# A change to a kernel

A Trainium2 kernel in raw Bass. Each change is traced through the code before it is run; then its result is given, and at the end why.

## The inputs

From the reference program:

~~~python
D_MODEL = 1024
BATCH = 1
SEQ = 128
DEPTH = 2
DEC_BATCH = 1
DEC_SEQ = 512
PAST_LEN = 128
GRID_W = 64
N_HEADS = 8
HEAD_DIM = 64
W_ATT = N_HEADS * HEAD_DIM
NA_ROWS = 8
NA_COLS = 16
NA_SPAN = 2 * NA_COLS
ROPE_BASE = 10000.0
Q_BLOCK = 128
W_CONV = 512
CONV_K = 31
W_POOL = 512
POOL_WINDOWS = (2, 4, 8, 16)
POOL_GROUP = W_POOL // len(POOL_WINDOWS)
W_SGU = 512
SGU_GROUPS = 4
SGU_GROUP_W = W_SGU // SGU_GROUPS
SGU_CHUNK = 128
N_BRANCH = 4
BRANCH_W = 512
N_EXPERTS = 16
EC_CAPACITY = 2
D_EXPERT = 1024
EPS = 1e-6
NEG_INF = -1e30
IN_SIZES = (W_ATT, W_ATT, W_ATT, 2 * W_CONV, W_POOL, W_SGU, W_SGU, N_BRANCH * D_MODEL)
D_IN = sum(IN_SIZES)
IN_SPLITS = tuple(int(s) for s in np.cumsum(IN_SIZES)[:-1])
kernel_name = "hybrid_diffusion_parallel_mixer_step"
_drawn_inputs = setup_inputs
def setup_inputs(seed: int = 0) -> dict:
    key = jax.random.key(seed)
    ks = iter(jax.random.split(key, 40))
    nrm = lambda shape, s: jax.random.normal(next(ks), shape, jnp.float32) * s
    D = D_MODEL
    return {
        'x_prompt': nrm((BATCH, SEQ, D), 1.0),
        'x_sample': nrm((DEC_BATCH, DEC_SEQ, D), 1.0),
        'cache_k': nrm((DEC_BATCH, DEPTH, N_HEADS, PAST_LEN, HEAD_DIM), 1.0),
        'cache_v': nrm((DEC_BATCH, DEPTH, N_HEADS, PAST_LEN, HEAD_DIM), 1.0),
        'c': nrm((DEC_BATCH, D), 1.0),
        'c_ctx': nrm((D,), 1.0),
        'w_ada': nrm((DEPTH, D, 6 * D), 0.5 * D ** -0.5),
        'b_ada': nrm((DEPTH, 6 * D), 0.02),
        'norm1_g': 1.0 + nrm((DEPTH, D), 0.02),
        'w_in': nrm((DEPTH, D, D_IN), D ** -0.5),
        'rpb': nrm((DEPTH, N_HEADS, 2 * NA_ROWS - 1, 2 * NA_COLS - 1), 0.1),
        'conv_w': nrm((DEPTH, CONV_K, W_CONV), CONV_K ** -0.5),
        'conv_b': nrm((DEPTH, W_CONV), 0.02),
        'conv_ln_g': 1.0 + nrm((DEPTH, W_CONV), 0.02),
        'conv_ln_b': nrm((DEPTH, W_CONV), 0.02),
        'pool_w': nrm((DEPTH, len(POOL_WINDOWS), POOL_GROUP, POOL_GROUP), POOL_GROUP ** -0.5),
        'pool_scale': 1.0 + nrm((DEPTH, W_POOL), 0.02),
        'sgu_ln_g': 1.0 + nrm((DEPTH, W_SGU), 0.02),
        'sgu_ln_b': nrm((DEPTH, W_SGU), 0.02),
        'sgu_w': nrm((DEPTH, SGU_GROUPS, SGU_CHUNK, SGU_CHUNK), SGU_CHUNK ** -0.5),
        'sgu_b': 1.0 + nrm((DEPTH, SGU_GROUPS, SGU_CHUNK), 0.02),
        'w_branch': nrm((DEPTH, N_BRANCH, BRANCH_W, D), BRANCH_W ** -0.5),
        'w_out': nrm((DEPTH, D, D), D ** -0.5),
        'norm2_g': 1.0 + nrm((DEPTH, D), 0.02),
        'w_router': nrm((DEPTH, D, N_EXPERTS), D ** -0.5),
        'w1': nrm((DEPTH, N_EXPERTS, D, D_EXPERT), D ** -0.5),
        'w3': nrm((DEPTH, N_EXPERTS, D, D_EXPERT), D ** -0.5),
        'w2': nrm((DEPTH, N_EXPERTS, D_EXPERT, D), D_EXPERT ** -0.5),
        'final_g': 1.0 + nrm((D,), 0.02),
    }
def setup_inputs(seed=0):
    import zlib
    import numpy as np
    out = dict(_drawn_inputs(seed))
    spreads = {}
    factors = {'cache_k': 3.915,
     'cache_v': 3.288,
     'norm1_g': 2.902,
     'rpb': 8.0,
     'conv_b': 7.116,
     'conv_ln_g': 8.0,
     'conv_ln_b': 21.395,
     'pool_scale': 8.0,
     'sgu_ln_g': 8.0,
     'sgu_ln_b': 8.0,
     'sgu_b': 8.0,
     'norm2_g': 6.863,
     'final_g': 7.448}
    for name, (base, spread) in spreads.items():
        noise = np.random.default_rng([zlib.crc32(name.encode()), seed]).standard_normal(out[name].shape)
        drawn = base * np.exp(spread * noise) if base else spread * noise
        out[name] = __import__('jax').numpy.asarray(drawn.astype(out[name].dtype))
    for name, factor in factors.items():
        out[name] = (out[name] * factor).astype(out[name].dtype)
    return out
~~~

## The kernel

This version passes the check below. Parts that the changes do not touch are left out, as marked.

~~~python
from contextlib import ExitStack
import numpy as np
import concourse.bass as bass
from concourse import mybir
F32 = mybir.dt.float32
U32 = mybir.dt.uint32
I32 = mybir.dt.int32
ALU = mybir.AluOpType
ACT = mybir.ActivationFunctionType
AX = mybir.AxisListType.X
P = 128
LAYERS = 2
D = 1024
KC = D // P
LAT, CTX = 512, 128
TOK = LAT + CTX
# ... lines 17 to 20 left out
GRID_W, ROWS, COLS = 64, LAT // 64, 16
BW = 512
BC = BW // P
# ... lines 24 to 30 left out
NE = 16
CAPL, CAPC = 2 * LAT // NE, 2 * CTX // NE
CAP = CAPL + CAPC
HELPED = 48
HALVES = 2 * NE
EPS = 1e-6
NEG = -1e30
SLOTS = 3
# ... lines 39 to 43 left out
WIDE = 48
# ... lines 45 to 55 left out
PAIRED = ("pool", "u", "q", "k", "val")
PROJ = 2 * len(PAIRED)
MIX_ORDER = []
GATE_PAIRS = KC // 2 * 4
HK = KC // 2
for _l in range(LAYERS):
    _order = [("ada", _n) for _n in range(ADA_EARLY[0])] if _l == 0 else []
    for _name in PHASES:
        _n = ada_phase(_l, _name)
        _order += [(_name, 0)] if (_l, _name) != (0, "conv0") else []
        _order += [("ada", _n)] if _n is not None else []
    _order.insert(ADA_EARLY[0] if _l == 0 else 0, ("sums", 0))
    _order += [("pair", _p) for _p in range(GATE_PAIRS)]
    MIX_ORDER.append(_order + [("out", 0), ("out", 1)])
# ... lines 70 to 91 stand in the diff
        if _b[0] in PHASE_SLOT:
            _slot = PHASE_SLOT[_b[0]]
        elif _b[0] == "ada":
            _slot = ada_slot(_l, _b[1])
        else:
            _slot = SUM_SLOT if _b[0] == "sums" or _b == ("out", 0) else PAIR_SLOTS[_l][0 if _b[0] == "out" else _b[1] % 2]
        take(_slot, _l, _b)
# ... lines 99 to 107 stand in the diff
    return k // 2 + 1 if (l, norm) == (0, 0) else 4 + 2 * l + norm
SQUARES = [("in", 0), ("conv", 0), ("mix", 0), ("in", 1), ("conv", 1), ("mix", 1), ("in", 2)]
SQ_AT, ADD_AT, NORM_AT = {}, {}, {}
_sq = _add = _norm = 0
for _key in SQUARES:
    SQ_AT[_key], ADD_AT[_key] = _sq, _add
    _later = _key[0] == "in" and _key[1]
    _sq += 0 if _later else BC if _key[0] == "conv" else KC
    _add += 0 if _later else 3 if _key[0] == "conv" else KC - 1
    if _key[0] != "conv":
        NORM_AT[_key] = _norm
        _norm += 1
PER_LAYER = dict(
    x_stored=16, x_back=16, params_in=16, cache_in=32, pads_zero=1,
    tile_done=13, conv_sig=8, conv_in=8, pool_in=8, u_ready=4, zv_ready=5, q_in=8, k_in=8, v_in=8,
    conv_summed=1, conv_mean=1, conv_centred=8, conv_var=1, conv_norm=6, conv_ready=4,
    pool_d=4, poolw_done=4, pool_ready=8, sgu_norm=5, sgu_mixed=4, sgu_ready=4, turned=8, roped=8,
    v_turned=5, v_tok=5, prob_pad=1, bias_built=24,
    s_done=20, s_ready=40, p_exp=40, p_norm=40, p_turned=40, pt_ready=40, o_done=20, o_ready=8,
    h_sum=4, h_third=1, sum_ready=104, gate_step=182, gate_copy=104, gate_sum=104, gate_sig=32, br_done=8, br_terms=12, br_sums=48, br_step=84, br_copy=48, br_sum=48, br_read=32, br_used=24, out_done=8, ctx_out_done=2, x_mixed=8, xc_mixed=2, ctx_squared=2, ctx_norm_sum=1, ctx_var=1, ctx_root=1, xc_norm=1, hc_act=4, hc_pool=4,
    logits=2, logit_rows=2, logit_turned=2, logit_sub=2, aff_exp=2, aff_ready=2, aff_turned=2, aff_copied=2,
    gates_laid=1,
    xs_first=3, xs_parked=15, xs_ready=15, a_done=32, b_done=32, b_used=32, sil_ready=32, act_ready=32,
    gates_wide=1, index_ready=9, y_done=32, y_copied=33, y_scaled=32, y_added=15, y_helped=1, x_ready=2, sq_act=5, sq_dve=3, sq_pool=1, sq_sum=1)
def _layout(parts):
    at, out = 0, {}
# ... lines 134 to 137 left out
PAR, NPAR = _layout([("b_ada", 48), ("g1", KC), ("g2", KC), ("conv_b", BC), ("conv_g", BC),
                     ("conv_beta", BC), ("pool_scale", BC), ("conv_w", BC * TAPS), ("router", KC * NE),
# ... lines 140 to 147 left out
def step_kernel(nc, a):
    with ExitStack() as ctx:
        def sb(name, n):
            return ctx.enter_context(nc.sbuf_tensor(name, [P, n], F32))
        def sem(name):
            return ctx.enter_context(nc.semaphore(name))
        ring = sb("ring", SLOTS * 4096)
        region_x = sb("region_x", KC * TOK)
        hT = sb("hT", KC * TOK)
        region_m = sb("region_m", KC * TOK)
        region_b = sb("region_b", 3 * BC * TOK + BC * 656)
        region_r = sb("region_r", 7168)
        params = sb("params", NPAR)
        consts = sb("consts", NCON)
        sq = sb("sq", 2 * 656)
        sig = sb("sig", 2 * TOK)
        rstd = sb("rstd", 656)
        mod = sb("mod", 96)
# ... lines 166 to 171 stand in the diff
        def con(name, n):
            return consts[:, CON[name]:CON[name] + n]
        x = region_m[:, :].rearrange("p (k t) -> p k t", k=KC)
        h = hT[:, :].rearrange("p (k t) -> p k t", k=KC)
        ones, ident, perm = con("ones", P), con("ident", P), con("perm", P)
        cosT, sinT = con("cos", LAT), con("sin", LAT)
        mod3 = mod[:, :].rearrange("p (c g) -> p c g", g=2)
        msc = mscale[:, :].rearrange("p (n k g) -> p n k g", n=2, g=2)
        sq2 = sq[:, :].rearrange("p (b t) -> p b t", b=2)
        sig2 = sig[:, :].rearrange("p (b t) -> p b t", b=2)
        br_att = region_b[:, 0:2560].rearrange("p (c t) -> p c t", c=BC)
        br_pool = region_b[:, 2560:5120].rearrange("p (c t) -> p c t", c=BC)
        br_sgu = region_b[:, 5120:7680].rearrange("p (c t) -> p c t", c=BC)
        br_conv = region_b[:, 7680:7680 + BC * 656].rearrange("p (c t) -> p c t", c=BC)
        YP = CPAD + LAT + CPAD + CTX + CPAD
        ypad = region_b[:, 0:BC * YP].rearrange("p (b t) -> p b t", b=BC)
        vT = br_att
        first_block = region_x[:, 1024:5120]
        ada_row = region_x[:, 0:1024].rearrange("p (b n) -> p b n", b=2)
        ada_row_next = region_x[:, 4096:5120].rearrange("p (b n) -> p b n", b=2)
        mod_next = sig[:, 0:96].rearrange("p (c g) -> p c g", g=2)
        ada_part = small[:, 80:112].rearrange("p (m g c) -> p m g c", m=4, g=4)
        zp = region_r[:, 0:4 * PLEN].rearrange("p (c t) -> p c t", c=BC)
        zp_flat = region_r[:, 0:4 * PLEN]
        psum_a = region_r[:, 4 * PLEN:5 * PLEN]
        psum_b = region_r[:, 5 * PLEN:6 * PLEN]
# ... lines 198 to 200 left out
        k_rot = region_r[:, 0:2048].rearrange("p (c t) -> p c t", c=PAIRS)
        val = region_r[:, 2048:4608].rearrange("p (t c) -> p t c", t=TT)
        ck = region_r[:, 4608:5120].rearrange("p (c t) -> p c t", c=PAIRS)
        cv = region_r[:, 5120:5632]
        bias_m = region_r[:, 5632:7168].rearrange("p (b v s) -> p b v s", b=2, v=3)
        bias_w = rstd[:, 0:ROWS * WIDE].rearrange("p (r s) -> p r s", r=ROWS)
# ... lines 207 to 210 left out
        h_sums = ring[:, SUM_SLOT * 4096:SUM_SLOT * 4096 + 3 * HK * HALF].rearrange("p (s k t) -> p s k t", s=3, k=HK)
# ... lines 212 to 216 left out
        br_terms = region_b[:, 2560:4480].rearrange("p (s k t) -> p s k t", s=3, k=BK)
        branch = [region_b[:, 4480:5120], params[:, PAR["sgu_g"] + TOK:PAR["sgu_g"] + 2 * TOK]]
# ... lines 219 to 228 left out
        proj_sums = [region_x[:, 1024 + b * 512:1024 + (b + 1) * 512].rearrange("p (k n) -> p k n", k=HK) for b in range(3)]
# ... lines 230 to 233 left out
        def proj_block(l, q):
            return BLOCK_AT[l][PAIRED[q // 2], 0]
        def proj_weights(l, q):
            at = SLOT_OF[proj_block(l, q)] * 4096
            return ring[:, at:at + 4096].rearrange("p (k n) -> p k n", k=KC)[:, :, q % 2 * 2 * P:(q % 2 + 1) * 2 * P]
        def pair_weights(l, p):
            at = PAIR_SLOTS[l][p % 2] * 4096
            return ring[:, at:at + 2048].rearrange("p (k n) -> p k n", k=KC), \
                ring[:, at + 2048:at + 3072].rearrange("p (k n) -> p k n", k=BC)
        gv = region_x[:, 2560:5120].rearrange("p (t c) -> p t c", t=TT)
        mixed = region_x[:, 1920:2560]
        ctx_sq = sig[:, 128:128 + KC * CTX].rearrange("p (k t) -> p k t", k=KC)
        nmax, rsum, rinv = small[:, 0:2], small[:, 2:4], small[:, 4:6]
        stats6 = small[:, 8:38].rearrange("p (t s) -> p t s", t=TT)
        stats2 = small[:, 38:48].rearrange("p (t s) -> p t s", t=TT)
# ... lines 249 to 260 stand in the diff
        GATE_BANKS = [(PS[1][:, 1, 0:6 * CAP], 0, 6), (PS[3][:, 0, 0:6 * CAP], 6, 6), (PS[3][:, 1, 0:4 * CAP], 12, 4)]
        gates_laid = sq[0:NE, 0:NE * CAP].rearrange("p (e c) -> p e c", e=NE)
        x_sq = region_x[:, :].rearrange("p (k t) -> p k t", k=KC)
        logit_flat = region_r[:, 1664:2304]
        affW = region_r[0:NE, 640:1280]
        best = region_r[0:NE, 1280:1280 + CAP]
        aff = rstd[:, 0:80].rearrange("p (t e) -> p t e", t=TT)
        best_raw = region_r[0:NE, 1536:1536 + CAP].bitcast(U32)
        index = region_r[0:NE, 1536:1536 + CAP].bitcast(I32)
        rt_max, rt_sum = small[:, 56:61], small[:, 61:66]
        slot_loaded = [sem(f"slot_loaded{i}") for i in range(len(slots))]
        slot_used = [sem(f"slot_used{i}") for i in range(len(slots))]
        x_in = [sem("x_in0"), sem("x_in1")]
        start_in, mod_in, consts_in, first_in = sem("start_in"), sem("mod_in"), sem("consts_in"), sem("first_in")
        cond_in, cond_ready = sem("cond_in"), sem("cond_ready")
        stored, kv_stored, bias_in = sem("stored"), sem("kv_stored"), sem("bias_in")
        out_ready = sem("out_ready")
        names = """x_stored x_back params_in cache_in dve_step pool_step
            squared square_used norm_sum var_ready root_ready xr_ready h_ready hc_ready ada_rows ada_row_in ada_turned ada_part_in ada_half mod_sum mod_ready
            tile_done conv_sig conv_in pool_in u_ready zv_ready q_in k_in v_in
            pads_zero conv_summed conv_mean conv_centred conv_var conv_norm conv_ready
            pool_d poolw_done pool_ready sgu_norm sgu_mixed sgu_ready turned roped
            v_turned v_tok prob_pad bias_built
            s_done s_ready p_exp p_norm p_turned pt_ready o_done o_ready
            h_sum h_third sum_ready gate_step gate_copy gate_sum gate_sig br_done br_terms br_sums br_step br_copy br_sum br_read br_used out_done ctx_out_done x_mixed xc_mixed ctx_squared ctx_norm_sum ctx_var ctx_root xc_norm hc_act hc_pool
            logits logit_rows logit_turned logit_sub aff_exp aff_ready aff_turned aff_copied
            gates_laid
            xs_first xs_parked xs_ready a_done b_done b_used sil_ready act_ready
            gates_wide index_ready y_done y_copied y_scaled y_added y_helped x_ready sq_act sq_dve sq_pool sq_sum""".split()
        S = {n: sem(n) for n in names}
        block = ctx.enter_context(nc.Block())
        def linker(eng, own):
            n = {}
            def inc(ins, name=own, by=1):
                n[name] = n.get(name, 0) + by
                ins.then_inc(S[name], by)
                return n[name]
            def link(ins, name=own):
                eng.wait_ge(S[name], inc(ins, name))
            return link, inc
        def needs(eng, l):
            def need(name, n):
                eng.wait_ge(S[name], l * PER_LAYER[name] + n)
            return need
# ... lines 305 to 312 stand in the diff
                sp.dma_start(region_m[:, at], a["x0"][:, at]).then_inc(x_in[half], 16)
            for slot in range(len(slots)):
                sp.sem_inc(slot_used[slot], 1)
            for l in range(LAYERS):
                need = needs(sp, l)
                def expert_block(n):
                    if n < FIRST_BLOCKS:
                        return a["w_first"][l, n]
                    n -= FIRST_BLOCKS
# ... lines 322 to 354 stand in the diff
            sp.wait_ge(stored, 16 * KC)
            sp.wait_ge(kv_stored, 2 * 16 * LAYERS)
        @block.tensor
        def _(pe):
            pending = []
            def mm(*args, **kw):
                ins = pe.matmul(*args, **kw)
                if pending:
                    ins.then_inc(slot_used[pending.pop(0)], 1)
                return ins
            def weights(n, turns=0):
                s = SLOT_OF[n]
                pe.wait_ge(slot_loaded[s], 16 * (FILL_OF[n] + 1 + turns))
                return slots[s].rearrange("p (k n) -> p k n", k=KC)
            def read(n):
                pending.append(SLOT_OF[n])
# ... lines 371 to 376 left out
            def norm_sum(key):
# ... lines 378 to 385 left out
                need = needs(pe, key[1] - 1)
                for step, (name, n, k) in enumerate((("sq_dve", 1, 5), ("sq_act", 3, 2), ("sq_pool", 1, 1), ("sq_sum", 1, 7))):
# ... lines 388 to 395 left out
            def layer(l):
                need = needs(pe, l)
                block_at = BLOCK_AT[l]
# ... lines 399 to 422 left out
                def ada_rows(l, n, ps):
                    w = weights(BLOCK_AT[l]["ada", n])
# ... lines 425 to 432 left out
                    read(BLOCK_AT[l]["ada", n])
# ... lines 434 to 480 left out
                if l:
                    read(block_at["conv0", 0])
# ... lines 483 to 490 left out
                read(block_at["conv1", 0])
# ... lines 492 to 546 left out
                for q, phase in ((0, "pool"), (2, "u")):
# ... lines 548 to 552 left out
                    read(block_at[phase, 0])
# ... lines 554 to 567 left out
                read(block_at["v", 0])
# ... lines 569 to 584 left out
                def turn(name, src, m, n):
# ... lines 586 to 588 left out
                    else:
                        need("conv_norm", 2)
# ... lines 591 to 622 left out
                read(block_at["q", 0])
# ... lines 624 to 631 left out
                read(block_at["k", 0])
# ... lines 633 to 639 left out
                read(block_at["val", 0])
                units = attention_units()
                pair_scores = PS[2][:, 0, :], PS[3][:, 1, :]
                def scores(u):
# ... lines 644 to 653 left out
                    if cb is None:
# ... lines 655 to 667 left out
                def turn_probs(u, hb):
# ... lines 669 to 671 left out
                    for i, (c0, _, _) in enumerate(key_chunks(units[u][1])):
                        last = pe.transpose(PS[2][:, 1, i * P:(i + 1) * P], prob[:, hb, c0:c0 + P], ident)
                    last.then_inc(S["p_turned"], 1)
                def weigh_values(u):
# ... lines 676 to 679 left out
                    if cb is None and m + 1 < PAIRS:
                        need("s_ready", 2 * u + 3)
                    chunks = key_chunks(cb)
                    for i, (_, n, src) in enumerate(chunks):
                        for hb in range(2):
                            rows, cols = slice(hb * HD, (hb + 1) * HD), slice((2 * m + hb) * HD, (2 * m + hb + 1) * HD)
                            out = PS[2][rows, 0, 384:512] if cb is None else PS[3][rows, 0, cb * P:(cb + 1) * P]
# ... lines 687 to 750 left out
                for p in range(GATE_PAIRS):
                    n, i, q = GATE_ORDER[p // 4], 2 * p, p + PROJ
                    weights(block_at["pair", p])
# ... lines 754 to 788 left out
                    if p == GATE_PAIRS - 1:
                        read(sums)
# ... lines 791 to 810 left out
                    if p < GATE_PAIRS - 2:
                        read(block_at["pair", p])
                read(block_at["pair", GATE_PAIRS - 2])
                read(block_at["pair", GATE_PAIRS - 1])
# ... lines 815 to 832 left out
                for m in range(KC):
# ... lines 834 to 840 left out
                    if m % 4 == 3:
                        last.then_inc(S["ctx_out_done"], 1)
                        read(block_at["out", m // 4])
# ... lines 844 to 852 left out
                def logits(where, chunks):
                    b, at = (0, slice(0, LAT)) if where == "lat" else (1, slice(LAT, TOK))
                    for k in chunks:
# ... lines 856 to 859 left out
                        router = PAR["router"] + k * NE
# ... lines 861 to 879 left out
                def turn_affinities(part):
                    need("aff_ready", part)
                    turn_tokens(part == 1, lambda t: aff[:, t, :], NE, "aff_turned")
# ... lines 883 to 895 left out
                a_ps, b_ps = PS[0][:, 0, 0:HC], PS[0][:, 1, 0:HC]
                y_ps = PS[1][:, 0, 0:HC]
                def spread_gates():
                    need("gates_laid", 1)
                    if l + 1 < LAYERS:
                        pe.wait_ge(S["ada_part_in"], ADA_BLOCKS * (l + 1) + ADA_EARLY[l + 1])
                    for ps, e, n in GATE_BANKS:
                        last = pe.matmul(ps, ones[0:NE, :], sq[0:NE, e * CAP:(e + n) * CAP], start=True, stop=True)
                    last.then_inc(S["gates_wide"], 1)
                def expert_block(n, turns, ps, moving, done):
                    w = weights(EXP_AT[l] + n, turns)
                    for m in range(4):
                        for k in range(KC):
                            for at in range(0, P, WCOLS):
                                z = (m, k, at) == (3, KC - 1, P - WCOLS)
                                ins = (pe.matmul if z else mm)(
                                    ps[at:at + WCOLS, m * CAP:(m + 1) * CAP],
# ... lines 913 to 919 stand in the diff
                    expert_block(n, turns, a_ps, xs, "a_done")
                    if not first:
                        need("b_used", i)
                    expert_block(n + 1, turns, b_ps, xs, "b_done")
                def down_block(i, n, turns):
                    need("y_copied", i - 1)
                    need("act_ready", i - 1)
                    expert_block(n, turns, y_ps, act, "y_done")
                need("xs_first", 3)
                up_blocks(0, 0, 0, True)
                spread_gates()
                up_blocks(1, 2, 0, False)
                with pe.Fori(1, NE) as e:
                    need("xs_ready", e)
                    up_blocks(2 * e, FIRST_BLOCKS, e - 1, False)
                    down_block(2 * e, FIRST_BLOCKS + 2, e - 1)
                    up_blocks(2 * e + 1, FIRST_BLOCKS + 3, e - 1, False)
                    down_block(2 * e + 1, FIRST_BLOCKS + 5, e - 1)
                for b in range(LAST_BLOCKS):
                    need("y_copied", HALVES - 1 + b)
                    need("act_ready", HALVES)
                    expert_block(FIRST_BLOCKS + LOOP_BLOCKS + b, 0, y_ps, act, "y_done")
# ... lines 942 to 946 left out
        @block.scalar
        def _(sc):
# ... lines 949 to 961 left out
            def modulate(l, norm, chunks=range(KC)):
                at = KC * NORM_AT["mix" if norm else "in", l]
                for k in chunks:
                    sc.wait_ge(S["mod_ready"], mods(l, norm, k))
                    sc.wait_ge(S["xr_ready"], at + k + 1)
                    if k < ACT_CHUNKS:
                        sc.activation(h[:, k, LAT:TOK], h[:, k, LAT:TOK], ACT.Identity, scale=msc[:, norm, k, 1:2],
                                      bias=mod3[:, 24 * norm + k, 1:2])
                    sc.activation(h[:, k, 0:LAT], h[:, k, 0:LAT], ACT.Identity, scale=msc[:, norm, k, 0:1],
                                  bias=mod3[:, 24 * norm + k, 0:1]).then_inc(S["h_ready"], 1)
# ... lines 972 to 980 left out
            def layer(l):
                need = needs(sc, l)
# ... lines 983 to 1074 left out
                def conv_roots():
                    need("conv_norm", 2)
                    sc.activation(rstd[:, 0:CLEN], rstd[:, 0:CLEN], ACT.Sqrt).then_inc(S["root_ready"], 1)
                def conv_silu(c):
                    need("conv_norm", 2 + c + 1)
                    for t0, at, n in ((0, 0, LAT), (LAT, CCTX, CTX)):
                        last = sc.activation(br_conv[:, c, t0:t0 + n], br_conv[:, c, at:at + n], ACT.Silu,
                                             scale=par("conv_g", BC)[:, c:c + 1],
                                             bias=par("conv_beta", BC)[:, c:c + 1])
# ... lines 1084 to 1140 left out
                def exp_scores(u, hb):
                    need("s_ready", 2 * u + hb + 1)
                    lo = 320 if units[u][1] is None else 64
                    sc.activation(prob[:, hb, lo:448], prob[:, hb, lo:448], ACT.Exp,
                                  bias=nmax[:, hb:hb + 1], accum_out=rsum[:, hb:hb + 1]).then_inc(S["p_exp"], 1)
# ... lines 1146 to 1245 left out
                for k in range(KC):
                    sc.wait_ge(S["mod_ready"], mods(l, 1, k))
                    sc.wait_ge(S["xr_ready"], KC * NORM_AT["mix", l] + k + 1)
                    sc.activation(h[:, k, 0:LAT], h[:, k, 0:LAT], ACT.Identity, scale=msc[:, 1, k, 0:1],
                                  bias=mod3[:, 24 + k, 0:1]).then_inc(S["h_ready"], 1)
# ... lines 1251 to 1257 left out
                for k in range(4):
                    sc.activation(h[:, k, LAT:TOK], h[:, k, LAT:TOK], ACT.Identity, scale=msc[:, 1, k, 1:2],
                                  bias=mod3[:, 24 + k, 1:2]).then_inc(S["hc_act"], 1)
# ... lines 1261 to 1269 left out
                def silu(i):
                    need("a_done", i + 1)
                    if i >= 2:
                        need("act_ready", i // 2 * 2)
                    sc.activation(sil[i % 2], PS[0][:, 0, 0:HC], ACT.Silu).then_inc(S["sil_ready"], 1)
                def next_slots(e, c0, c1):
                    if e < NE:
                        return take_slots(nc, sc, mybir.EngineType.Activation, index, e, h, xs_next, c0, c1)
                next_slots(1, 0, CAP // 2)
                silu(0)
                next_slots(1, CAP // 2, CAP).then_inc(S["xs_parked"], 1)
                silu(1)
                for e in range(1, NE):
                    if e < NE - 1:
                        need("xs_ready", e)
                        next_slots(e + 1, 0, CAP // 2)
                    silu(2 * e)
                    if e < NE - 1:
                        next_slots(e + 1, CAP // 2, CAP).then_inc(S["xs_parked"], 1)
# ... lines 1289 to 1295 left out
        @block.vector
        def _(v):
# ... lines 1298 to 1330 left out
            def layer(l):
                need = needs(v, l)
# ... lines 1333 to 1420 left out
                for b, t0, t1 in ((0, 0, LAT), (1, CCTX, CLEN)):
                    link(v.tensor_scalar(rstd[:, t0:t1], PS[3][:, b, 0:t1 - t0], 1.0 / BW, EPS, ALU.mult, ALU.add),
                         "conv_norm")
# ... lines 1424 to 1428 left out
                for c in range(BC):
                    inc(v.tensor_tensor(br_conv[:, c, 0:CLEN], br_conv[:, c, 0:CLEN], rstd[:, 0:CLEN], ALU.mult),
                        "conv_norm")
# ... lines 1432 to 1463 left out
                def biased(u, hb):
# ... lines 1465 to 1469 left out
                    if cb is not None:
                        need("bias_built", 3 * (2 * m + hb + 1))
# ... lines 1472 to 1474 left out
                    lo = 320 if cb is None else 64
                    v.tensor_reduce(nmax[:, hb:hb + 1], pr[:, lo:448], AX, ALU.max, negate=True)\
                        .then_inc(S["s_ready"], 1)
                def normed(u, hb):
                    lo = 320 if units[u][1] is None else 64
# ... lines 1480 to 1517 left out
                def branch_sums(p):
                    at = BLOCK_AT[l]["pair", p]
                    v.wait_ge(slot_loaded[SLOT_OF[at]], 16 * (FILL_OF[at] + 1))
# ... lines 1521 to 1579 left out
                def mix_context(part):
                    need("ctx_out_done", part + 1)
# ... lines 1582 to 1601 left out
                def affinities_first(part):
# ... lines 1603 to 1605 left out
                    by_grp = PS[2][:, part - 1, 0:n * P].rearrange("p (t g s) -> p t s g", t=n, g=4)[:, :, 0:NE, :]
                    link(v.tensor_reduce(at, by_grp, AX, ALU.add))
                    link(v.tensor_reduce(rt_max[:, t0:t0 + n], at, AX, ALU.max))
                    link(v.tensor_tensor(at, at, rt_max[:, t0:t0 + n].unsqueeze(2).broadcast_to([P, n, NE]), ALU.subtract),
                         "logit_sub")
                def affinities_last(part):
# ... lines 1612 to 1616 left out
                    link(v.tensor_tensor(at, at, rt_sum[:, t0:t0 + n].unsqueeze(2).broadcast_to([P, n, NE]), ALU.mult),
# ... lines 1618 to 1626 left out
                link(v.tensor_copy(affW[:, 0:LAT], PS[2][0:NE, 0, :]), "aff_copied")
# ... lines 1628 to 1642 left out
                link(v.tensor_copy(affW[:, LAT:TOK], PS[2][0:NE, 1, 0:CTX]), "aff_copied")
                for c in range(CAPL, CAP, 8):
                    top(c, CAPL, LAT, TOK, CAPC)
                link(v.tensor_scalar(best_raw[:, CAPL:CAP], best_raw[:, CAPL:CAP], float(LAT), None, ALU.add), "index_ready")
                take_slots(nc, v, mybir.EngineType.DVE, index, 0, h, xs, CAPL + 5, CAPL + 11).then_inc(S["xs_first"], 1)
                v.tensor_tensor(gates_laid, best.unsqueeze(1).broadcast_to([NE, NE, CAP]),
                                ident[0:NE, 0:NE].unsqueeze(2).broadcast_to([NE, NE, CAP]), ALU.mult).then_inc(S["gates_laid"], 1)
                for g, (c0, c1) in enumerate(((0, CAPL), (CAPL, CAP))):
# ... lines 1651 to 1653 left out
                def copy_y(j):
                    e, half = divmod(j, 2)
                    rows = slice(4 * half, 4 * half + 4)
                    need("y_done", j + 1)
# ... lines 1658 to 1660 left out
                    gates = bank[:, (e - first) * CAP:(e - first + 1) * CAP]
                    v.tensor_tensor(y_gated[e % 2][:, rows, :], PS[1][:, 0, 0:HC].rearrange("p (k c) -> p k c", k=4),
# ... lines 1663 to 1666 left out
                    v.tensor_tensor(y_gated[e % 2][:, rows, :], y_gated[e % 2][:, rows, :], gates.unsqueeze(1).broadcast_to([P, 4, CAP]),
                                    ALU.mult).then_inc(S["y_scaled"], 1)
                v.sem_inc(S["y_copied"], 1)
                for i in range(HALVES):
                    e, half = divmod(i, 2)
                    need("b_done", i + 1)
                    need("sil_ready", i + 1)
                    if half == 0:
                        inc(v.tensor_tensor(sil[0], PS[0][:, 1, 0:HC], sil[0], ALU.mult), "b_used")
                    elif e < NE - 1:
# ... lines 1677 to 1680 left out
                    if half:
                        link(v.tensor_tensor(flat(act)[:, HC:2 * HC], PS[0][:, 1, 0:HC], sil[1], ALU.mult), "b_used")
                        v.tensor_copy(flat(act)[:, 0:HC], sil[0]).then_inc(S["act_ready"], 2)
                    if i == HALVES - 2 and l + 1 < LAYERS:
                        v.wait_ge(S["params_in"], 16 * (l + 2))
                        modulation(l + 1, 0, "g1", mod_next)
                need("y_scaled", HALVES - 2)
                need("y_added", NE - 2)
                add_slots(nc, v, mybir.EngineType.DVE, index, NE - 2, x, y_gated, HELPED, CAP).then_inc(S["y_helped"], 1)
                copy_y(HALVES - 2)
                copy_y(HALVES - 1)
                need("y_scaled", HALVES)
                need("y_added", NE - 1)
                need("y_helped", 1)
                add_slots(nc, v, mybir.EngineType.DVE, index, NE - 1, x, y_gated, CAP // 2, CAP).then_inc(S["x_ready"], 1)
# ... lines 1696 to 1712 left out
        @block.gpsimd
        def _(g):
# ... lines 1715 to 1731 left out
                    g.wait_ge(S["mod_ready"], mods(l, norm, k))
                    g.wait_ge(S["xr_ready"], at + k + 1)
                    g.tensor_scalar(h[:, k, LAT:TOK], h[:, k, LAT:TOK], msc[:, norm, k, 1:2],
                                    mod3[:, 24 * norm + k, 1:2], ALU.mult, ALU.add).then_inc(S["hc_ready"], 1)
            def layer(l):
                need = needs(g, l)
                if l:
                    g.wait_ge(S["x_ready"], l * PER_LAYER["x_ready"])
                link(g.memset(ypad, 0.0))
                g.memset(zp, 0.0).then_inc(S["pads_zero"], 1)
                for n in range(ADA_EARLY[0] if l == 0 else 0):
                    ada_sum(l, n, mod3)
                    modulate_context(0, 0, (2 * n, 2 * n + 1))
                if l:
# ... lines 1746 to 1752 stand in the diff
                link(g.tensor_tensor(h_sums[:, 1], h_high[:, :, right], h_sums[:, 0], ALU.subtract), "h_sum")
                link(g.tensor_tensor(h_sums[:, 2], h_sums[:, 1], h_high[:, :, left], ALU.subtract), "h_sum")
                need("x_stored", 16)
                link(g.tensor_tensor(early_third, h_high[:, :, right], h_low[:, :, right], ALU.subtract), "h_sum")
                g.sem_inc(slot_loaded[SUM_SLOT], 16)
                def weight_sums(q):
                    if q < PROJ:
                        at, w, (sum1, sum2, sum4) = proj_block(l, q), proj_weights(l, q), proj_sums
                    else:
                        at, w, (sum1, sum2, sum4) = BLOCK_AT[l]["pair", q - PROJ], pair_weights(l, q - PROJ)[0], w_sums[l]
                    g.wait_ge(slot_loaded[SLOT_OF[at]], 16 * (FILL_OF[at] + 1))
                    w11, w12 = w[:, 0:HK, 0:P], w[:, HK:KC, 0:P]
                    w21, w22 = w[:, 0:HK, P:2 * P], w[:, HK:KC, P:2 * P]
                    def free(step):
# ... lines 1767 to 1781 left out
                def pool_chunk(c):
# ... lines 1783 to 1794 left out
                    for e, (at, apart) in enumerate(((0, PCTX - PPAD), (LAT - 8, PCTX - PPAD - LAT + CTX))):
                        ends = region_r[:, base + at:base + at + 2 * apart].rearrange("p (b t) -> p b t", b=2)[:, :, 0:8]
# ... lines 1797 to 1832 left out
                    low, high = branch_in[n][:, 0:BK, :], branch_in[n][:, BK:BC, :]
                    def free(step):
                        if p > 4:
                            need("br_step", old - 7 + step)
                        else:
                            need("br_read", 8)
                    free(2)
                    link(g.tensor_tensor(br_terms[:, 0], low[:, :, right], low[:, :, left], ALU.subtract), "br_terms")
                    free(4)
                    link(g.tensor_tensor(br_terms[:, 1], high[:, :, right], br_terms[:, 0], ALU.subtract), "br_terms")
                    free(5)
                    link(g.tensor_tensor(br_terms[:, 2], br_terms[:, 1], high[:, :, left], ALU.subtract), "br_terms")
                    link(g.tensor_tensor(low[:, :, right], high[:, :, right], low[:, :, right], ALU.subtract), "br_terms")
                need("roped", 2 * PAIRS)
# ... lines 1847 to 1855 stand in the diff
                    for var in range(3):
                        at = WIDE // 3 - 8 * var
                        g.tensor_tensor(
                            bias_m[:, head % 2, var, :].rearrange("p (g r j) -> p g r j", g=4, r=ROWS),
                            bias_w[:, :, at:at + 32].rearrange("p r (g j) -> p g r j", g=4),
                            mask[:, var, :].rearrange("p (g j) -> p g j", g=4).unsqueeze(2).broadcast_to([P, 4, ROWS, 8]),
                            ALU.add).then_inc(S["bias_built"], 1)
                weight_sums(PROJ)
                build_bias(0)
                build_bias(1)
                for p in range(1, GATE_PAIRS):
                    weight_sums(PROJ + p)
                    if p >= 4 and p % 4 == 0:
                        branch_terms(p)
                    if p in (3, 6, 8):
                        head = 2 * (3, 6, 8).index(p) + 2
                        build_bias(head)
                        build_bias(head + 1)
# ... lines 1874 to 1884 left out
                take_slots(nc, g, mybir.EngineType.Pool, index, 0, h, xs, CAPL + 11, CAP).then_inc(S["xs_first"], 1)
                def add_rows(e):
# ... lines 1887 to 1889 left out
                    last = e == NE - 1
                    if last:
                        need("y_helped", 1)
                    slots_here = {NE - 1: CAP // 2, NE - 2: HELPED}.get(e, CAP)
                    ins = add_slots(nc, g, mybir.EngineType.Pool, index, e, x, y_gated, 0, slots_here)
                    ins.then_inc(S["x_ready" if last else "y_added"], 1)
                for e in range(NE):
# ... lines 1897 to 1905 left out
        _, at = nc.values_load_multi_w_load_instructions(
            index[e:e + 1, c:c + n], engines=(which,), min_val=0, max_val=TOK - 1,
            skip_runtime_bounds_check_because="top-k places are columns of a row of TOK")
# ... lines 1909 to 1912 left out
        last = eng.tensor_tensor(x[:, :, token], x[:, :, token], y_gated[e % 2][:, :, c:c + 1], ALU.add)
# ... lines 1914 to 1923 left out
def attention_units():
    return [(pair, cb) for pair in range(PAIRS) for cb in (0, 1, 2, 3, None)]
def key_chunks(cb):
    if cb is None:
# ... lines 1928 to 1933 left out
def _constants():
# ... lines 1935 to 1951 left out
    for var, cb in enumerate((0, 1, 3)):
# ... lines 1953 to 1976 left out
def kernel(**inputs):
    import concourse.bacc as bacc
# ... lines 1979 to 1985 left out
    w_ada = i["w_ada"]
    first_two = w_ada[:, :, 0:2 * D].reshape(L, D, 2, 4, D // 4).transpose(0, 1, 3, 2, 4).reshape(L, D, 2 * D)
    ada, into = _blocks(np.concatenate([first_two, w_ada[:, :, 2 * D:]], -1)), _blocks(np.concatenate(parts, -1))
    at = {name: n for n, name in enumerate(PHASES)}
# ... lines 1990 to 1997 left out
    w_mix = [np.stack([weight_block(l, *b) for b in MIX_ORDER[l] if b[0] not in ("sums", "pair")]) for l in range(L)]
    w_ada = np.stack([weight_block(1, *b) for b in NEXT_ADA])
# ... lines 2000 to 2002 left out
    w_exp = w_exp.reshape(L, HALVES + 2, 3, P, 4096)
    w_first, w_last = w_exp[:, 0:2, 0:2].reshape(L, FIRST_BLOCKS, P, 4096), w_exp[:, HALVES:, 2]
    w_exp = w_exp[:, 2:HALVES]
    params = np.zeros((L, P, NPAR), np.float32)
    row = lambda v: np.broadcast_to(v.reshape(L, 1, -1), (L, P, v[0].size))
    for name, value in (
# ... lines 2009 to 2012 left out
            ("router", i["w_router"].reshape(L, KC, P, NE).transpose(0, 2, 1, 3).reshape(L, P, -1)),
# ... lines 2014 to 2019 left out
    wide = np.zeros((L, HEADS, 15, 31 + 2 * 24), np.float32)
    wide[..., 24:55] = i["rpb"]
    q = np.arange(P)
    qrow, qcol = (q // 8) % 8, (q // 64) * 8 + q % 8
    at_row = np.arange(ROWS)[None, :] - qrow[:, None] + 7
    at_col = np.arange(WIDE)[None, :] - 16 - qcol[:, None] + 15 + 24
    bias = wide[:, :, at_row[:, :, None], at_col[:, None, :]]
    arrays = {
        "x0": tokens.T.reshape(KC, P, TOK).transpose(1, 0, 2).reshape(P, -1),
        "cond": np.concatenate([np.stack([i["c"][0], i["c_ctx"]], -1).reshape(KC, P, 2).transpose(1, 0, 2)
                                .reshape(P, -1), np.zeros((P, 30), np.float32)], 1),
        "consts": consts, "params": params, "bias": bias,
        "w_conv0": weight_block(0, "conv0", 0), "w_mix0": w_mix[0], "w_mix1": w_mix[1], "w_ada": w_ada, "w_pair": w_pair, "w_exp": w_exp, "w_first": w_first, "w_last": w_last,
        "ck": i["cache_k"][0].reshape(L, PAIRS, 2, P, HD).transpose(0, 2, 4, 1, 3).reshape(L, P, PAIRS, P),
# ... lines 2034 to 2040 stand in the diff
        a[name] = nc.dram_tensor(f"out_{name}", shape, F32, kind="ExternalOutput").ap()
    step_kernel(nc, a)
    r = run(nc, [{f"in_{k}": v for k, v in arrays.items()}], core_ids=[0]).results[0]
    y = r["out_y"].transpose(1, 0, 2).reshape(D, TOK).T
    new_k = r["out_new_k"].reshape(L, 2, HD, PAIRS, CTX).transpose(0, 3, 1, 4, 2).reshape(1, L, HEADS, CTX, HD)
    new_v = r["out_new_v"].reshape(L, CTX, HEADS, HD).transpose(0, 2, 1, 3)[None]
    return (np.ascontiguousarray(y[LAT:][None]), np.ascontiguousarray(y[:LAT][None]),
            np.ascontiguousarray(new_k), np.ascontiguousarray(new_v))
~~~

## The check

Each version is built for the chip and then run in the instruction-level simulator with its race detector on. The run must end, and the outputs must be finite and agree with the reference within bounds. A version can fail by a data race, a semaphore race, a deadlock, NaN or inf, wrong values, a read of memory that it has not written, or a refusal by the build. The simulator fills memory that was never written with NaN and refuses most reads of bytes that still belong to an earlier tile.

## Change 1, to the kernel above

~~~diff
--- before.py
+++ after.py
@@ -70,22 +70,33 @@
 NEXT_ADA = [("ada", _n) for _n in range(ADA_EARLY[1])]
 EXP_BLOCKS = 6
 FIRST_BLOCKS, LOOP_BLOCKS, LAST_BLOCKS = 4, 3 * (HALVES - 2), 2
-SLOT_OF, FILL_OF, MIX_AT, EXP_AT, BLOCK_AT = [], [], [], [], [{}, {}]
+SLOT_OF, FILL_OF, USED_OF, TENANT_OF, MIX_AT, EXP_AT, BLOCK_AT = [], [], [], [], [], [], [{}, {}]
 PAIR_SLOTS = [(2, 0), (2, 0)]
 SUM_SLOT = 1
 ADA_SLOTS = (0, 1, 2, 0)
-EARLY_SLOT = 6
-EXP_SLOTS = [(3, 4, 5, 1, 2, 0), (3, 4, 0, 1, 5, 2)]
+FIRST_SLOTS = (7, 3, 6, 0)
+LOOP_SLOTS = (4, 1, 5, 2, 7, 3)
+AHEAD = 8
 PHASE_SLOT = dict(conv0=2, conv1=0, pool=2, u=0, v=2, q=0, k=2, val=0)
 def ada_slot(l, n):
     if n < ADA_EARLY[0]:
         return n % SLOTS
     return 2 if (l, n) == (0, 4) else {5: 2, 6: 0, 7: 2, 8: 0, 9: 2, 10: 0, 11: 2}.get(n, 0)
-def take(slot, l=None, block=None):
+def take(slot, l=None, block=None, expert=None):
     if block:
         BLOCK_AT[l][block] = len(SLOT_OF)
-    FILL_OF.append(SLOT_OF.count(slot))
+    before = [i for i, s in enumerate(SLOT_OF) if s == slot]
+    FILL_OF.append(len(before))
+    USED_OF.append(sum(TENANT_OF[i][1] is None for i in before))
     SLOT_OF.append(slot)
+    TENANT_OF.append((before[-1] if before else None, expert))
+def expert_done(n):
+    if n < FIRST_BLOCKS:
+        return ("a_done", "b_done")[n % 2], n // 2 + 1
+    if n >= FIRST_BLOCKS + LOOP_BLOCKS:
+        return "y_done", HALVES - LAST_BLOCKS + 1 + n - FIRST_BLOCKS - LOOP_BLOCKS
+    i, kind = divmod(n - FIRST_BLOCKS, 3)
+    return (("a_done", i + 3), ("b_done", i + 3), ("y_done", i + 1))[kind]
 for _l in range(LAYERS):
     MIX_AT.append(len(SLOT_OF))
     for _n, _b in enumerate(MIX_ORDER[_l]):
@@ -99,9 +110,8 @@
     for _n, _b in enumerate(NEXT_ADA if _l == 0 else []):
         take(ADA_SLOTS[_n], 1, _b)
     EXP_AT.append(len(SLOT_OF))
-    take(EARLY_SLOT)
-    for _n in range(EXP_BLOCKS * NE - 1):
-        take(EXP_SLOTS[_l][_n % EXP_BLOCKS])
+    for _n in range(EXP_BLOCKS * NE):
+        take(FIRST_SLOTS[_n] if _n < FIRST_BLOCKS else LOOP_SLOTS[(_n - FIRST_BLOCKS) % EXP_BLOCKS], expert=(_l, _n))
 def tile_count(phase, m):
     return m + 1 + {"conv0": 0, "conv1": 4, "v": 8}[phase]
 def mods(l, norm, k):
@@ -166,6 +176,7 @@
         mscale = sb("mscale", 2 * 2 * KC)
         cond = sb("cond", 2 * KC + 30)
         small = sb("small", 112)
+        spare = sb("spare", 4096)
         PS = [ctx.enter_context(nc.psum_tensor(f"ps{i}", [P, 2, 512], F32)) for i in range(4)]
         def par(name, n):
             return params[:, PAR[name]:PAR[name] + n]
@@ -249,12 +260,12 @@
         vroot = small[:, 48:53]
         merged = region_x[:, :].rearrange("p (k t) -> p k t", k=KC)
         slots = [ring[:, b * 4096:(b + 1) * 4096] for b in range(SLOTS)] + \
-            [region_b[:, 6144:10240], region_b[:, 2048:6144], region_x[:, 0:4096], region_r[:, 3072:7168]]
+            [region_b[:, 6144:10240], region_b[:, 2048:6144], region_x[:, 0:4096], region_r[:, 3072:7168], spare[:, :]]
         xs = region_r[:, 0:KC * CAP].rearrange("p (k c) -> p k c", k=KC)
         HC = 4 * CAP
-        sil = [region_r[:, 3200 + b * HC:3200 + (b + 1) * HC] for b in range(2)]
+        sil = [region_x[:, 4096 + b * HC:4096 + (b + 1) * HC] for b in range(2)]
         xs_next = region_b[:, 0:KC * CAP].rearrange("p (k c) -> p k c", k=KC)
-        act = region_r[:, 4608:4608 + KC * CAP].rearrange("p (f c) -> p f c", f=KC)
+        act = region_b[:, 640:640 + KC * CAP].rearrange("p (f c) -> p f c", f=KC)
         y_gated = [region_r[:, 1664:2304].rearrange("p (k c) -> p k c", k=KC),
                    region_r[:, 2560:3200].rearrange("p (k c) -> p k c", k=KC)]
         token_gates = region_b[:, 1280:1920].rearrange("p (k c) -> p k c", k=KC)
@@ -305,8 +316,12 @@
         @block.sync
         def _(sp):
             def load(n, src):
-                s = SLOT_OF[n]
-                sp.wait_ge(slot_used[s], FILL_OF[n] + 1)
+                s, last = SLOT_OF[n], TENANT_OF[n][0]
+                if last is not None and TENANT_OF[last][1]:
+                    l, block = TENANT_OF[last][1]
+                    needs(sp, l)(*expert_done(block))
+                else:
+                    sp.wait_ge(slot_used[s], USED_OF[n] + 1)
                 sp.dma_start(slots[s][:, 0:src.shape[1]], src).then_inc(slot_loaded[s], 16)
             for half in range(2):
                 at = slice(half * KC * TOK // 2, (half + 1) * KC * TOK // 2)
@@ -322,33 +337,52 @@
                     return a["w_exp"][l, n // 3, n % 3] if n < LOOP_BLOCKS else a["w_last"][l, n - LOOP_BLOCKS]
                 def load_expert(n):
                     load(EXP_AT[l] + n, expert_block(n))
+                def load_bias(head):
+                    if head:
+                        need("bias_built", 3 * head)
+                    else:
+                        need("conv_norm", 2 + BC)
+                    sp.dma_start(bias_w, a["bias"][l, head]).then_inc(bias_in, 16)
                 whole = 0
                 for n, (name, p) in enumerate(MIX_ORDER[l]):
                     if name == "sums":
                         continue
+                    if name == "pair" and p in (4, 7, 9):
+                        load_bias({4: 3, 7: 5, 9: 7}[p])
                     load(MIX_AT[l] + n, a["w_pair"][l, p] if name == "pair" else a[f"w_mix{l}"][whole])
                     whole += name != "pair"
+                    if name == "pair" and p in (0, 1, 3, 6, 8):
+                        load_bias({0: 0, 1: 1, 3: 2, 6: 4, 8: 6}[p])
+                    if (name, p) == ("pair", 11):
+                        load_expert(0)
                     if (name, p) == ("pair", 12):
                         need("o_ready", 2 * PAIRS)
                         sp.wait_ge(kv_stored, 2 * 16 * (l + 1))
-                        load_expert(0)
+                        load_expert(2)
                     if (name, p) == ("pair", 13):
                         need("br_step", 56)
                         load_expert(1)
                     if (l, n) == (0, 0):
                         sp.dma_start(first_block, a["w_conv0"]).then_inc(first_in, 16)
                 need("br_read", 32)
-                load_expert(2)
+                load_expert(4)
                 if l == 0:
                     for n, b in enumerate(NEXT_ADA[:SLOTS]):
                         load(BLOCK_AT[1][b], a["w_ada"][n])
-                for n in range(3, EXP_BLOCKS * NE):
-                    if SLOT_OF[EXP_AT[l] + n] == SLOTS + 2:
-                        need("ctx_out_done", 2)
+                else:
+                    load_expert(3)
+                    load_expert(5)
+                need("ctx_out_done", 2)
+                load_expert(6)
+                if l == 0:
+                    for at, b in enumerate(NEXT_ADA[SLOTS:], SLOTS):
+                        load(BLOCK_AT[1][b], a["w_ada"][at])
+                    load_expert(5)
+                load_expert(7)
+                if l == 0:
+                    load_expert(3)
+                for n in range(AHEAD, EXP_BLOCKS * NE):
                     load_expert(n)
-                    if (l, n) == (0, 3):
-                        for at, b in enumerate(NEXT_ADA[SLOTS:], SLOTS):
-                            load(BLOCK_AT[1][b], a["w_ada"][at])
             for k in range(KC):
                 sp.wait_ge(out_ready, k + 1)
                 sp.dma_start(a["y"][:, k, :], h[:, k, :]).then_inc(stored, 16)
@@ -913,7 +947,6 @@
                                     w[:, k, m * P + at:m * P + at + WCOLS], moving[:, k, :],
                                     start=k == 0, stop=k == KC - 1, tile_position=(0, at))
                     ins.then_inc(S[done], 1)
-                    read(EXP_AT[l] + n)
                 def up_blocks(i, n, turns, first):
                     if not first:
                         need("sil_ready", i)
@@ -1746,7 +1779,11 @@
                     modulate_context(l, 0)
                 at_sums = BLOCK_AT[l]["sums", 0]
                 left, right = slice(0, HALF), slice(HALF, TOK)
-                g.wait_ge(slot_used[SUM_SLOT], FILL_OF[at_sums] + 1)
+                last = TENANT_OF[at_sums][0]
+                if last is not None and TENANT_OF[last][1]:
+                    needs(g, l - 1)(*expert_done(TENANT_OF[last][1][1]))
+                else:
+                    g.wait_ge(slot_used[SUM_SLOT], USED_OF[at_sums] + 1)
                 g.wait_ge(S["h_ready"], KC * (NORM_AT["in", l] + 1))
                 g.wait_ge(S["hc_ready"], (KC - ACT_CHUNKS) * (l + 1))
                 link(g.tensor_tensor(h_sums[:, 0], h_low[:, :, right], h_low[:, :, left], ALU.subtract), "h_sum")
@@ -1847,9 +1884,6 @@
                 g.memset(prob[:, :, 0:64], 0.0).then_inc(S["prob_pad"], 1)
                 mask = con("mask", 96).rearrange("p (v s) -> p v s", v=3)
                 def build_bias(head):
-                    if head:
-                        need("bias_built", 3 * head)
-                    g.dma_start(bias_w, a["bias"][l, head]).then_inc(bias_in, 16)
                     g.wait_ge(bias_in, l * (16 * HEADS) + 16 * (head + 1))
                     if head >= 2:
                         need("s_ready", 10 * (head // 2) - 3 + head % 2)
@@ -2034,7 +2068,8 @@
         "cv": i["cache_v"][0].transpose(0, 2, 1, 3).reshape(L, P, BW),
     }
     arrays = {k: np.ascontiguousarray(v) for k, v in arrays.items()}
-    nc = bacc.Bacc("TRN2", target_bir_lowering=False, num_devices=1)
+    nc = bacc.Bacc("TRN2", target_bir_lowering=False, num_devices=1,
+                   dynamic_dma_scratch_size=64)
     a = {k: nc.dram_tensor(f"in_{k}", v.shape, F32, kind="ExternalInput").ap() for k, v in arrays.items()}
     a["x_store"] = nc.dram_tensor("x_store", (P, KC * TOK), F32, kind="Internal").ap()
     for name, shape in (("y", (P, KC, TOK)), ("new_k", (L, P, PAIRS, CTX)), ("new_v", (L, CTX, BW))):
~~~

### Trace

1. Hunks, in order.
- Tables: adds `USED_OF`, `TENANT_OF`, `expert_done`, `FIRST_SLOTS`, `LOOP_SLOTS`; slot 7 is new.
- The expert `take` loop uses the new slots.
- `spare` (4096 floats) is allocated and becomes slot 7.
- `sil` moves to region_x[4096:4736], `act` to region_b[640:1280].
- `load` waits on a_done/b_done/y_done after an expert tenant, otherwise on slot_used.
- SP order changes, and the bias DMAs move to SP.
- PE drops `read` for expert blocks.
- Pool's sums wait changes; `build_bias` loses its DMA and a wait.
- The DMA scratch becomes 64.

2. Does `expert_done` name the right counts? Expert blocks run 0..95. n=0 gives a_done 1, 1 gives b_done 1, 2 gives a_done 2, 3 gives b_done 2. Block 4 has i=0, kind 0: a_done 3, the third `up_blocks` call, correct. Block 6: y_done 1, and `down_block(2)` is the first down call, correct. Block 49: 45 = 3*15+0, a_done 18; the loop has e = 1 + 45//6 = 8, first half, 2e+1 = 17, plus 3 for the odd half gives half 17, count 18, agreed. Block 93: 89 = 3*29+2, y_done 30. Blocks 94 and 95: y_done 31 and 32. Each `done` rides the block's last matmul, and matmuls complete in program order as the Trainium skill's TensorE page states, so the count proves the slot was read.

3. Do slot_loaded counts match? In the `Fori`, `weights` adds e-1 turns, and six blocks per trip use 4,1,5,2,7,3 once each. Slot 7: block 0 is fill 0, block 8 fill 1, block 14 fill 2, consistent. Blocks 94 and 95 fall on slots 4 and 1. A load follows its tenant's completion, so two DMAs on one slot are never in flight together.

4. Does slot_used count right without the expert reads? `USED_OF` counts only prior tenants without an expert tag. `read` still runs for mix, sums and ada blocks. Slot 7 starts at `slot_used >= 1`, and SP's `sem_inc` loop covers `len(slots)` = 8. Could a pending increment be traced inside the `Fori` and repeat? `up_blocks(0)` alone issues many `mm` calls and empties `pending` before the loop. Closed.

5. Load order per slot, layer 0. Taken order on slot 0: ada0, ada3, block 3; on slot 1: ada1, block 5; on slot 2: ada2, block 7. SP issues 4, ada0..2, 6, ada3, 5, 7, 3. Each slot keeps its order. Block 3 waits for ada3's release, carried at the latest by the first `mm` of `up_blocks(0)`, whose blocks 0 and 1 were loaded earlier. Then 8 waits a_done 1, 9 waits b_done 1, 10 waits a_done 3. Layer 1: block 3 waits pair 15's read, block 5 out0's, block 7 out1's. No circle among these. Pool's sums in layer 1 follow block 95, so they wait y_done 32 of layer 0: correct.

6. Does new `sil` collide? `ada_row_next` is region_x[4096:5120]. `spread_gates` waits on `ada_part_in` straight after `up_blocks(0)`, so PE's work on those rows must precede `up_blocks(0)` in program order. `silu(0)` waits a_done 1, so those reads are finished. `merged` readers on PE are earlier too. Slot 5 ends at 4096. `x_sq` for the next norm comes after x_ready, past the last `sil` read.

7. Does new `act` collide? xs_next is region_b[0:640], token_gates starts at 1280, slot 4 at 2048. The next `ypad` memset waits x_ready, after y_done 32. First write comes after b_done 2. Slot 6 (region_r 3072:7168) shares 3072:3200 with `y_gated[1]`; that is first written after y_done 3, while slot 6's only block ends at a_done 2. Slot 6 loads behind the same o_ready and kv_stored waits that guarded it before.

8. Guards for the other early loads: block 1 (slot 3) keeps `br_step` 56, block 4 (slot 4) follows `br_read` 32, block 6 (slot 5) follows `ctx_out_done` 2. Their lifetimes close.

9. Bias data: `bias_w` is rstd[0:384]. Head 0 waits conv_norm 2+4 = 6, the last multiply that reads rstd, so its write is ordered after printed readers. Head h waits bias_built 3h, all earlier builds. `bias_in` reaches l*128+16(h+1), one DMA at a time. The removed Pool wait has its twin on SP. Whether left-out rope lines use rstd is not visible.

10. Can bias on SP deadlock? Head 1 is issued after pair 1 loads, which needs the `val` read released by a later `mm`; head 1's build is needed by the first attention units. PE must reach an `mm` before blocking on those scores; the deciding lines 644 to 667 and 754 to 788 are left out. Head 3 precedes pair 4's load and needs bias_built 9, so s_ready 7 (unit 3) and `weight_sums` of pair 3. Pool already ran head 2's build before pair 4's sums, so PE could not rely on those sums before unit 3. The same holds for 5 before pair 7 (s_ready 17) and 7 before pair 9 (s_ready 27). Only an attention unit placed between the pair's `weights` wait and its sums would close a circle; the printed lines show none.

11. Space: `spare` adds 16384 bytes, while scratch falls from 16 KiB to 64 bytes. The SBUF page gives 224 KiB active with that carveout taken off, so the limit rises by almost exactly the growth. NPAR and NCON are partly hidden, so the total cannot be formed. The printed Pool DMA is removed, so no printed software-generated descriptor needs the scratch.

12. Weighing: no certain fault appears. The riskiest new access is the head-0 bias DMA into rstd, closed by `need("conv_norm", 2 + BC)`; `sil` over `ada_row_next` is next, closed by a_done 1. Remaining risk is a circle through SP's bias waits, and space. The forecast is a pass.

Verdict before the run: it passes the check (chance of passing: 73 in 100).

### Result

The version passed the check. It also gave the right result on a Trainium2 chip.

## Why change 1 passed

A near version deadlocked:

~~~text
DeadlockException: Deadlock detected!
simulate(): machine quiescent with 43 timeline(s) still parked — deadlock:
  core 0 I-10538: parked on SemWait { wait: SyncWait { sync_type: semaphore, id: 223, ant_name: Some("a_done"), wait_mode: sem_ge_imm, wait_value: Some(7), wait_reg: None }, receive_overhead_ns: 4 }
  core 0 I-197: parked on SemWait { wait: SyncWait { sync_type: semaphore, id: 111, ant_name: Some("slot_used3"), wait_mode: sem_ge_imm, wait_value: Some(3), wait_reg: None }, receive_overhead_ns: 0 }
[cut]
~~~

From that version to this one (the hunks that bear on the fault; one other is left out):

~~~diff
--- before.py
+++ after.py
@@ -83,9 +83,19 @@
         return n % SLOTS
     return 2 if (l, n) == (0, 4) else {5: 2, 6: 0, 7: 2, 8: 0, 9: 2, 10: 0, 11: 2}.get(n, 0)
-def take(slot, l=None, block=None):
+def take(slot, l=None, block=None, expert=None):
     if block:
         BLOCK_AT[l][block] = len(SLOT_OF)
-    FILL_OF.append(SLOT_OF.count(slot))
+    before = [i for i, s in enumerate(SLOT_OF) if s == slot]
+    FILL_OF.append(len(before))
+    USED_OF.append(sum(TENANT_OF[i][1] is None for i in before))
     SLOT_OF.append(slot)
+    TENANT_OF.append((before[-1] if before else None, expert))
+def expert_done(n):
+    if n < FIRST_BLOCKS:
+        return ("a_done", "b_done")[n % 2], n // 2 + 1
+    if n >= FIRST_BLOCKS + LOOP_BLOCKS:
+        return "y_done", HALVES - LAST_BLOCKS + 1 + n - FIRST_BLOCKS - LOOP_BLOCKS
+    i, kind = divmod(n - FIRST_BLOCKS, 3)
+    return (("a_done", i + 3), ("b_done", i + 3), ("y_done", i + 1))[kind]
 for _l in range(LAYERS):
     MIX_AT.append(len(SLOT_OF))
@@ -102,5 +112,5 @@
     EXP_AT.append(len(SLOT_OF))
     for _n in range(EXP_BLOCKS * NE):
-        take(FIRST_SLOTS[_n] if _n < FIRST_BLOCKS else LOOP_SLOTS[(_n - FIRST_BLOCKS) % EXP_BLOCKS])
+        take(FIRST_SLOTS[_n] if _n < FIRST_BLOCKS else LOOP_SLOTS[(_n - FIRST_BLOCKS) % EXP_BLOCKS], expert=(_l, _n))
 def tile_count(phase, m):
     return m + 1 + {"conv0": 0, "conv1": 4, "v": 8}[phase]
@@ -307,6 +317,10 @@
         def _(sp):
             def load(n, src):
-                s = SLOT_OF[n]
-                sp.wait_ge(slot_used[s], FILL_OF[n] + 1)
+                s, last = SLOT_OF[n], TENANT_OF[n][0]
+                if last is not None and TENANT_OF[last][1]:
+                    l, block = TENANT_OF[last][1]
+                    needs(sp, l)(*expert_done(block))
+                else:
+                    sp.wait_ge(slot_used[s], USED_OF[n] + 1)
                 sp.dma_start(slots[s][:, 0:src.shape[1]], src).then_inc(slot_loaded[s], 16)
             for half in range(2):
@@ -934,5 +948,4 @@
                                     start=k == 0, stop=k == KC - 1, tile_position=(0, at))
                     ins.then_inc(S[done], 1)
-                    read(EXP_AT[l] + n)
                 def up_blocks(i, n, turns, first):
                     if not first:
@@ -1767,5 +1780,9 @@
                 at_sums = BLOCK_AT[l]["sums", 0]
                 left, right = slice(0, HALF), slice(HALF, TOK)
-                g.wait_ge(slot_used[SUM_SLOT], FILL_OF[at_sums] + 1)
+                last = TENANT_OF[at_sums][0]
+                if last is not None and TENANT_OF[last][1]:
+                    needs(g, l - 1)(*expert_done(TENANT_OF[last][1][1]))
+                else:
+                    g.wait_ge(slot_used[SUM_SLOT], USED_OF[at_sums] + 1)
                 g.wait_ge(S["h_ready"], KC * (NORM_AT["in", l] + 1))
                 g.wait_ge(S["hc_ready"], (KC - ACT_CHUNKS) * (l + 1))
~~~

The likeliest break was how PE frees expert slots around `pe.Fori`. `read` only queues a slot, and the next `mm` traced carries the increment. The body is traced once, so block 3's release, queued before the loop, lands on the body's first `mm` and repeats every trip, while block 9's, queued at the body's end, lands after the loop.

The kernel before the change survived this because blocks 3 and 9 shared a slot: `EXP_SLOTS[_l][2]`, which is 5, then 0. `FIRST_SLOTS` and `LOOP_SLOTS` put block 3 on slot 0 and block 9 on slot 3.

The near version kept `read(EXP_AT[l] + n)`. `slot_used3` got 1 from SP and 1 for block 1, never block 9's. Block 15, fill 2, waited for 3, exactly the parked SP wait. PE then lacks block 15, the last of trip 2, where `a_done` stands at 6, which fits the parked `a_done` 7.

This version removes that `read`. `load` and Pool's sums wait on `expert_done`, whose increment rides each block's own last matmul and so repeats correctly per trip. `USED_OF` leaves expert tenants out, and `up_blocks(0)` drains older releases before the loop. The rule comes from the code; matmul completion in program order comes from the Trainium skill's TensorE page.

The trace in hindsight. Steps 2 and 4 decided it: the done counts match every expert tenant, and step 4 asked whether a pending increment could repeat in the `Fori` and closed it.

Step 2 has one slip: block 49 is placed in the "first half". Trip 8 starts at block 46, so 49 is the second half, `up_blocks(17)`; its count, `a_done` 18, stands.

Step 6 inferred PE's `ada_row_next` order from the wait in `spread_gates`; the lines that set that order are left out. Steps 9 and 10 left rope's use of `rstd` and the attention placement open, and step 11 the space total. The result settles these: the build had room, and neither a race nor a circle appeared, with a right result on the chip too.

To carry over. When a loop body is traced once and releases are queued for a later instruction, check which slot's increment crosses the loop's entry and its end; if a slot table changes, check that those two slots are still the same or that nothing is carried across.
